# A change to a kernel

A Trainium2 kernel in Tile. Each change is traced through the code before it is run; then its result is given, and at the end why.

## The inputs

From the reference program:

~~~python
D_MODEL = 1024
BATCH = 1
SEQ = 512
DEPTH = 1
N_MIXERS = 4
CHUNK = 64
CONV_K = 5
PLE_DIM = 256
GDN_QK_HEADS = 8
GDN_V_HEADS = 16
GDN_HEAD_DIM = 128
GDN_KEY_WIDTH = GDN_QK_HEADS * GDN_HEAD_DIM
GDN_VAL_WIDTH = GDN_V_HEADS * GDN_HEAD_DIM
GDN_CONV_CH = 2 * GDN_KEY_WIDTH + GDN_VAL_WIDTH
GDN_IN = GDN_CONV_CH + GDN_VAL_WIDTH + 4 * GDN_V_HEADS
M2_D_INNER = 2 * D_MODEL
M2_HEAD_DIM = 64
M2_HEADS = M2_D_INNER // M2_HEAD_DIM
M2_GROUPS = 4
M2_HEADS_PER_GROUP = M2_HEADS // M2_GROUPS
M2_STATE = 128
M2_CONV_CH = M2_D_INNER + 2 * M2_GROUPS * M2_STATE
M2_IN = M2_D_INNER + M2_CONV_CH + 2 * M2_HEADS
HG_EXPAND = 128
HG_HEADS = D_MODEL // HG_EXPAND
HG_WIDTH = HG_HEADS * HG_EXPAND
HG_IN = 5 * HG_WIDTH
GLA_HEADS = 4
GLA_KEY_WIDTH = D_MODEL // 2
GLA_VAL_WIDTH = D_MODEL
GLA_K = GLA_KEY_WIDTH // GLA_HEADS
GLA_V = GLA_VAL_WIDTH // GLA_HEADS
GLA_GATE_RANK = 16
GLA_GATE_TEMP = 16.0
GLA_IN = 2 * GLA_KEY_WIDTH + 2 * GLA_VAL_WIDTH + 2 * GLA_GATE_RANK
~~~

## The kernel

This version passes the check below. Parts that the changes do not touch are left out, as marked.

~~~python
from contextlib import ExitStack
import concourse.bass as bass
import concourse.tile as tile
from concourse import mybir
from concourse._compat import with_exitstack
F32 = mybir.dt.float32
F32R = mybir.dt.float32r
BF16 = mybir.dt.bfloat16
I32 = mybir.dt.int32
AF = mybir.ActivationFunctionType
OP = mybir.AluOpType
AX = mybir.AxisListType
PSUM = bass.MemoryType.PSUM
P = 128
S = 512
D = 1024
KT = 8
NC_ = 4
NH = 16
NP = 8
ALPHA = 2.0 ** 0.25
# ... lines 22 to 31 left out
RA = 9
RB = 7
# ... lines 34 to 37 left out
R1 = 14
# ... lines 39 to 41 left out
TE = 'V'
# ... lines 43 to 45 left out
BK = 6
BW = 2
BNV = 4
BTH = 1
WDE = 'A'
NVE = 'A'
LAYE = 'V'
WU = 13
PE_ = ((0, 'l'), (1, 2, 3, 4, 5, 6, 7))
# ... lines 55 to 60 stand in the diff
    V, A, G, T = nc.vector, nc.scalar, nc.gpsimd, nc.tensor
    consts = ctx.enter_context(tc.tile_pool(name="consts", bufs=1, side="left"))
    psum = ctx.enter_context(tc.tile_pool(name="psum", bufs=2, space=PSUM))
    def PT(shape, tag):
        return psum.tile(shape, F32, name=tag, bufs=1 if tag in ("pmisc", "ps3") else 2)
    ENG = mybir.EngineType
# ... lines 67 to 70 left out
    x1p = ctx.enter_context(tc.tile_pool(name="x1p", bufs=1, side="left"))
    x1 = x1p.tile([P, NC_, D], F32, name="x1")
    lgp = x1p
    ROW = x1p.tile([P, 528], F32, name="ROW")
    DESC, Q1, IO256, IO512 = ROW[:, 0:8], ROW[:, 8:16], ROW[:, 16:272], ROW[:, 16:528]
    VAL = x1p.tile([P, 8, 3], F32, name="VAL")
    c1 = tr.enter_context(tc.tile_pool(name="c1", bufs=1, side="right"))
    cvw = c1.tile([P, 32, 5], F32, name="cvw")
    nc.sync.dma_start(cvw, a["conv_w"])
    V.tensor_scalar(cvw, cvw, 0.5, None, op0=OP.mult)
    nw = c1.tile([P, 1], F32, name="nw")
    nc.sync.dma_start(nw, a["norm_w"])
    V.tensor_scalar(nw, nw, 0.5, None, op0=OP.mult)
    negm = c1.tile([P, 2, P], F32, name="negm")
    V.tensor_scalar(negm[:, 0], LS, NEG, None, op0=OP.mult)
    V.tensor_scalar(negm[:, 1], US, NEG, None, op0=OP.mult)
    ab_pool = ctx.enter_context(tc.tile_pool(name="ab_pool", bufs=2, side="left"))
    big = tl.enter_context(tc.tile_pool(name="big", bufs=1, side="left"))
    wp = tl.enter_context(tc.tile_pool(name="wp", bufs=4, side="left"))
    sm = tr.enter_context(tc.tile_pool(name="sm", bufs=1, side="right"))
    wk = tr.enter_context(tc.tile_pool(name="wk", bufs=2, side="right"))
    hd = tr.enter_context(tc.tile_pool(name="hd", bufs=4, side="right"))
    gdnv = wk.tile([P, 2, 32], F32, name="r", bufs=3)
    nc.sync.dma_start(gdnv[:, 0], a["a_log"].to_broadcast([P, 32]))
    nc.sync.dma_start(gdnv[:, 1], a["dt_bias"].to_broadcast([P, 32]))
# ... lines 96 to 101 stand in the diff
    pz = psum.tile([P, S], F32, name="pin")
    for i in range(WU):
        T.matmul(pz, zw[:, 0:P], zw, start=(i == 0), stop=(i == WU - 1))
    xr2 = [ab_pool.tile([P, 4, S], F32, name="E") for _ in range(2)]
    xh = big.tile([P, KT, S], F32R, name="xh")
    xl = big.tile([P, KT, S], F32R, name="xl")
    wab = wp.tile([P, KT, 64], F32, name="wr", bufs=2)
    nc.sync.dma_start(wab, a["w_ab"])
    pab = psum.tile([P, NC_, 64], F32, name="pmisc", bufs=1)
    for kt in range(KT):
        xr = xr2[kt // 4][:, kt % 4]
        nc.sync.dma_start(xr, a["xT"][:, kt, :])
        A.activation(xh[:, kt], xr, AF.Copy)
        V.tensor_tensor(xl[:, kt], xr, xh[:, kt].bitcast(F32), op=OP.subtract)
        for c in range(NC_):
            T.matmul(pab[:, c, :], xr[:, c * P:(c + 1) * P], wab[:, kt, :],
                     start=(kt == 0 and c == 0), stop=(kt == KT - 1), skip_group_check=True)
    def sq(n, shape=(P, NC_, 32)):
        return sm.tile(list(shape), F32, name=n)
    def softplus(x, e, u, d):
        A.activation(e, x, AF.Abs)
        A.activation(e, e, AF.Exp, scale=-1.0)
        V.tensor_scalar(u, e, 2.0, None, op0=OP.add)
        V.reciprocal(u, u)
# ... lines 126 to 130 left out
        V.scalar_tensor_tensor(e, e, 1.0, u, op0=OP.add, op1=OP.mult)
        V.tensor_scalar(x, x, 0.0, None, op0=OP.max)
        V.scalar_tensor_tensor(x, e, 2.0, x, op0=OP.mult, op1=OP.add)
# ... lines 134 to 140 left out
    A.activation(nea, nea, AF.Exp)
# ... lines 142 to 146 left out
    for d in range(2):
        r = g.rearrange("p c (d h) -> p d c h", d=2)[:, d]
        for i, m in enumerate(((UI, LI), (LS, US), (ones, ones))):
# ... lines 150 to 168 left out
        A.activation(beta, lb, AF.Exp, scale=-1.0)
# ... lines 170 to 188 left out
    def after(ins, gate, sync=False):
        cls = mybir.DependencyClass.Sync if sync else mybir.DependencyClass.NoSync
        tc.add_manual_dep(ins.ins, gate.ins.name, mybir.DependencyInfo(cls, mybir.DependencyReason.DATA),
                          reason="order")
    def project(src, parts):
        ps = psum.tile([P, S], F32, name="pin")
# ... lines 195 to 212 left out
        A.activation(y, ps, AF.Copy, scale=cvw[:, m, 2:3])
# ... lines 214 to 219 left out
        V.scalar_tensor_tensor(y if dst is None else dst, th, 1.0, y, op0=OP.add, op1=OP.mult)
# ... lines 221 to 223 left out
        V.tensor_scalar(t.bitcast(I32), x.bitcast(I32), 1, None, op0=OP.arith_shift_right)
        V.tensor_scalar(y.bitcast(I32), t.bitcast(I32), -1.0, float(0x5F3759DF), op0=OP.mult, op1=OP.add)
        for _ in range(3):
# ... lines 227 to 230 left out
        V.tensor_scalar(t.bitcast(I32), x.bitcast(I32), 1, None, op0=OP.arith_shift_right)
        V.tensor_scalar(y.bitcast(I32), t.bitcast(I32), -1.0, float(0x5F3759DF), op0=OP.mult, op1=OP.add)
        V.tensor_scalar(x, x, -0.5, None, op0=OP.mult)
        for _ in range(3):
# ... lines 235 to 295 left out
    def pre(qt):
# ... lines 297 to 303 left out
        G.tensor_tensor(Nc, Nc, negb.to_broadcast([P, 32, 32]), op=OP.add)
        A.activation(Nc, Nc, AF.Exp)
        return Nc
    XS = x1[:, 1].rearrange("p (u i) -> p u i", u=32)
    def solve(qt):
# ... lines 309 to 324 left out
        X = XS
# ... lines 326 to 339 left out
    def lay(qt):
        Ec = x1[:, 2].rearrange("p (u i) -> p u i", u=32)
        Tc = x1[:, 0].rearrange("p (u i) -> p u i", u=32)
        X = XS
# ... lines 344 to 363 left out
    def build(qt, hf, Ec, T32, T64):
        EA = [ab_pool.tile([P, 8, 2, P], F32, name=n) for n in ("E", "AT")]
        E = [t[:, :, 0] for t in EA]
# ... lines 367 to 390 left out
        pq = psum.tile([P, 16, 32], F32, name="ps1")
# ... lines 392 to 398 left out
        for d in range(2):
            ds = slice(8 * d, 8 * d + 8)
# ... lines 401 to 405 left out
        pt = psum.tile([P, 16, 32], F32, name="ps1")
# ... lines 407 to 413 left out
        for d in range(2):
            ds = slice(8 * d, 8 * d + 8)
# ... lines 416 to 424 left out
        pq = psum.tile([P, 8, 64], F32, name="ps1")
# ... lines 426 to 430 left out
        A.activation(Q, pq, AF.Copy, scale=-1.0)
# ... lines 432 to 440 left out
    def steps(qt, hf):
        EA = eat[qt, hf]
# ... lines 443 to 457 left out
                        p1 = psum.tile([P, 2, 2, P], F32, name="ps1")
# ... lines 459 to 506 left out
    def finish(qt, get):
# ... lines 508 to 517 left out
        f = wk.tile([P, 2, NC_, 2], F32, name="ff")
# ... lines 519 to 523 left out
        for p in ps:
            oa = oacc[p]
            for e in range(2):
# ... lines 527 to 535 left out
                else:
                    oh, ol = get()[p][e]
# ... lines 538 to 543 left out
        A.activation(th, ps, AF.Tanh, scale=0.5)
        V.scalar_tensor_tensor(th, th, 1.0, ps, op0=OP.add, op1=OP.mult)
# ... lines 546 to 548 left out
    def fill():
        for h in range(8):
            o = wk.tile([P, S], F32, name="zs")
            nc.sync.dma_start(o, oz_dram[h])
            A.activation(ov[h][0], o, AF.Copy)
            V.tensor_tensor(ov[h][1], o, ov[h][0].bitcast(F32), op=OP.subtract)
            if h % 4 == 3:
                yield
        yc = None
        def back(m, yc):
# ... lines 559 to 564 left out
            V.scalar_tensor_tensor(x1[:, :, m * P:(m + 1) * P], xm, ALPHA, pt, op0=OP.mult, op1=OP.add)
        for m in range(8):
# ... lines 567 to 569 left out
            yc = wk.tile([P, S], F32, name="cv")
            A.activation(yc, ps, AF.Copy)
            yield
        back(7, yc)
    def weave(*streams):
        order = sorted(((lo + (hi - lo) * (i + 0.5) / n, k) for k, (n, _, _, lo, hi) in enumerate(streams)
                        for i in range(n)))
        for _, k in order:
            n, g, off, *_ = streams[k]
            if off:
                with tc.high_priority(off):
                    next(g, None)
            else:
                next(g, None)
        for n, g, *_ in streams:
            for _ in g:
                pass
    def projections(names):
        for w in names.split():
            {"k": do_k, "q": do_q, "v": do_v, "z": do_z, "n": norms, "b": lambda _: do_b()}[w[0]](int(w[1:]))
            yield
    def parts(f, items):
        for i in items:
            f(i)
            yield
    for _ in projections(P0):
        pass
    for _ in solve(0):
        pass
    sv = lay(0)
    weave((9, build(0, 0, *sv), 0, 0, 1), (len(P1.split()), projections(P1), 0, 0, 1))
    for k in range(8):
        qt, hf = k // 2, k % 2
        if hf == 1 and qt < 3:
            sv = lay(qt + 1)
        ws = [(8, steps(qt, hf), HSTEP, 0, 1)]
        if k < 7:
            ws.append((9, build((k + 1) // 2, (k + 1) % 2, *sv), HBUILD, 0, 1))
        if hf == 0 and qt:
            ws.append((2, finish(qt - 1, lambda: sink), 0, 0, 0.5))
        if k == 6:
            xs = [big.tile([P, KT, S], F32R, name=n) for n in ("xh", "xl")]
            ov = [tuple(t[:, h] for t in xs) for h in range(8)]
            for n in ("kcm", "qcm", "ktm"):
                ov.append(tuple(hd.tile([P, S], F32R, name=n, bufs=BK) for _ in range(2)))
            o2 = hd2.tile([P, 2, S], F32R, name="nv", bufs=BNV)
            ov.append((o2[:, 0], o2[:, 1]))
            sink = {4: ov[8:10], 5: ov[10:12]}
            fl = fill()
            ws.append((2, (next(fl) for _ in range(2)), 0, 0, 1))
        if k == 7:
            ws.append((F7, (next(fl) for _ in range(F7)), 0, 0, 1))
        if k in SK:
            ws.append((12, solve(SK.index(k) + 1), 0, SV, 1))
        if PK[k]:
            ws.append((len(PK[k].split()), projections(PK[k]), 0, 0, 1))
        weave(*ws)
    x1d = dramp.tile([S, D], F32, name="x1d")
    o4 = [tuple(hd.tile([P, S], F32R, name=n, bufs=BK) for n in t) for t in
          (("ktm", "ktm"), ("kcm", "qcm"), ("kcm", "qcm"), ("ktm", "ktm"))]
    w2 = [[ab_pool.tile([P, 2, D], F32R, name=n) for n in ("E", "AT")] for _ in range(2)]
    def split_w2():
        for h in range(4):
            for n in range(2):
                ns = slice(512 * n, 512 * n + 512)
                wr = wk.tile([P, 512], F32, name="dc", bufs=3)
                nc.sync.dma_start(wr, a["w_out2"][h, :, ns])
                wh, wl = (w[h // 2][:, h % 2, ns] for w in w2)
                A.activation(wh, wr, AF.Copy)
                G.tensor_tensor(wl, wr, wh.bitcast(F32), op=OP.subtract)
            yield
    wrg = wk.tile([P, KT, 38], F32, name="dc", bufs=3)
    nc.sync.dma_start(wrg, a["w_rt"])
    gwr = [wk.tile([P, KT, 36], F32, name="Q") for _ in range(2)]
    for i in range(2):
        V.tensor_tensor(gwr[i], wrg[:, :, 0:36], wrg[:, :, 36 + i:37 + i].to_broadcast([P, KT, 36]), op=OP.mult)
    gbT = lgp.tile([P, KT, 2], F32, name="gbT")
    V.tensor_copy(gbT, wrg[:, :, 36:38])
    psg = psum.tile([P, 2, 36], F32, name="ps3", bufs=1)
    for i in range(2):
        for kt in range(KT):
            T.matmul(psg[:, i], ones, gwr[i][:, kt], start=(kt == 0 and i == 0), stop=(kt == KT - 1),
# ... lines 652 to 677 left out
    ringa = rA.enter_context(tc.tile_pool(name="ringa", bufs=RA, side="left", reuse_waits="tile"))
    ringb = None
    turn = 0
    def ring(shape, dt=F32):
        nonlocal turn
        turn += 1
        return (ringa if (turn - 1) % (RA + RB) < RA else ringb).tile(shape, dt, name="w")
# ... lines 685 to 697 left out
        ps = [psum.tile([P, 512], F32, name="ps1" if c % 2 else "pin") for _ in range(2)]
# ... lines 699 to 704 left out
    def stats(c, ps):
        bs = wk.tile([P, 2, 6], F32, name="bs")
        for n in range(2):
            ns = slice(512 * n, 512 * n + 512)
            V.tensor_tensor(x1[:, c, ns], x1[:, c, ns], ps[n], op=OP.add)
        for n in range(2):
            V.bn_stats(bs[:, n], x1[:, c, 512 * n:512 * n + 512])
        mv = wk.tile([P, 2], F32, name="mv")
        V.bn_aggr(mv, bs)
        x, y, t, nm, ny = (wk.tile([P, 1], F32, name=n, bufs=4) for n in ("lx", "ly", "lt", "nm", "ny"))
        V.tensor_scalar(x, mv[:, 1:2], LN_EPS, None, op0=OP.add)
        rsqrt1(y, x, t)
        V.tensor_scalar(nm, mv[:, 0:1], -1.0, None, op0=OP.mult)
        V.tensor_tensor(ny, nm, y, op=OP.mult)
        return y, nm, ny
    def flip_rows(c):
        xT = []
        for n in range(2):
            pt = psum.tile([P, 4, P], F32, name="ps3" if n else "pmisc", bufs=1)
            for k in range(4):
                T.transpose(pt[:, k], x1[:, c, (4 * n + k) * P:(4 * n + k + 1) * P], ident)
            xT.append(wk.tile([P, 4, P], F32, name="zs" if n else "cv"))
            A.activation(xT[n], pt, AF.Copy)
        return xT
    def logits(c, xT, y, nm, _):
        pl = psum.tile([P, 36], F32, name="ps2")
        for kt in range(KT):
            T.matmul(pl, xT[kt // 4][:, kt % 4], gwr[0][:, kt], start=(kt == 0), stop=(kt == KT - 1))
        V.scalar_tensor_tensor(lg[:, c], gs[:, 0], nm, pl, op0=OP.mult, op1=OP.add)
        V.scalar_tensor_tensor(lg[:, c], lg[:, c], y, gs[:, 1], op0=OP.mult, op1=OP.add)
    def apply(c, y, nm, ny):
        A.activation(x1[:, c], x1[:, c], AF.Identity, bias=ny, scale=y)
    def store(c):
        stored.append(nc.sync.dma_start(x1d[c * P:(c + 1) * P, :], x1[:, c]))
    stored, ps, xT, mo = [], {}, {}, {}
    for i in range(NC_ + 3):
# ... lines 741 to 749 left out
        if i == NC_ - 1:
            wpj = ab_pool.tile([P, 2, D], F32, name="E")
            pT = ab_pool.tile([P, 2, S], F32, name="AT")
            for t, o, w, src in early_p:
                COPY[PCE](t[0](wpj, pT)[:, t[1], o:o + w], src)
    tr.close()
    ringb = rA.enter_context(tc.tile_pool(name="ringb", bufs=RB, side="left", reuse_waits="tile"))
    early = [load() for i in range(RA, R0)]
    for c in range(NC_):
        store(c)
        if R0 > RA:
# ... lines 761 to 769 stand in the diff
        for j in range(2):
            V.bn_stats(bs[:, j], src[:, j * 512:(j + 1) * 512])
        mv = pool.tile([P, 2], F32, name="mv", bufs=2)
        V.bn_aggr(mv, bs)
        x, y, t = (pool.tile([P, 1], F32, name=n, bufs=2) for n in ("lx", "ly", "lt"))
        V.tensor_scalar(x, mv[:, 1:2], LN_EPS, None, op0=OP.add)
        rsqrt1(y, x, t)
        V.scalar_tensor_tensor(dst, src, mv[:, 0:1], gb[:, 0], op0=OP.subtract, op1=OP.mult)
        V.scalar_tensor_tensor(dst, dst, y, gb[:, 1], op0=OP.mult, op1=OP.add)
    pj_d = dramp.tile([P, NC_, D], F32, name="pjd")
    def project_p(c):
        for n in range(2):
            ps = psum.tile([P, 512], F32, name="pin")
# ... lines 783 to 786 left out
            A.activation(pj, ps, AF.Copy)
            nc.sync.dma_start(pj_d[:, c, 512 * n:512 * n + 512], pj)
    t2 = ExitStack()
    ek = t2.enter_context(tc.tile_pool(name="ek", bufs=2, side="right", reuse_waits="tile"))
    rts = ExitStack()
    rt = rts.enter_context(tc.tile_pool(name="rt", bufs=1, side="right", reuse_waits="tile"))
    pjq = [ek.tile([P, 4, 512], F32, name="ws", bufs=WS) for _ in range(2)]
    IO32 = IO256[:, 0:32]
    def rtile(shape, name, dt=F32, pool=None):
        return (pool or rt).tile([P] + list(shape), dt, name=name)
    def flat(t):
        return t.rearrange("p k c -> p (k c)")
# ... lines 799 to 801 left out
    pre = rtile((1, 32), "pre")
    V.memset(pre[:, :, 0:8], 0.0)
    ohs = rtile((NC_ + 1, 32), "ohs", BF16)
    V.memset(ohs[:, NC_], 0.0)
    cq = per.tile([P, 8, NC_], F32, name="cq")
    cw = rtile((2, NC_), "cw", pool=per)
    def routing_engines():
        return tc.manual_schedule(engines={ENG.PE, ENG.DVE, ENG.Activation, ENG.Pool})
    fetched = []
    def fetch(q):
# ... lines 812 to 819 stand in the diff
    gl = lg[:, :, 0:4]
    elog = lg[:, :, 4:36].rearrange("p c (g e) -> p c e g", g=4)
    def first_max(src, n, nm, between=None):
        mx = rtile((NC_, 1), "mx" + nm)
        V.tensor_reduce(mx[:, :, 0], src, axis=AX.X, op=OP.max)
        oh = rtile((NC_, n), "oh" + nm)
        V.tensor_tensor(oh, src, mx.to_broadcast([P, NC_, n]), op=OP.is_equal)
        if between:
            between()
        V.tensor_tensor(oh, oh, DESC[:, None, 8 - n:8].to_broadcast([P, NC_, n]), op=OP.mult)
        km = rtile((NC_, 1), "km" + nm)
        V.tensor_reduce(km[:, :, 0], oh, axis=AX.X, op=OP.max)
        V.tensor_tensor(oh, oh, km.to_broadcast([P, NC_, n]), op=OP.is_equal)
        return mx, oh
    gm, ohg = first_max(gl, 4, "g")
    et = rtile((2, NC_, 32), "t32")[:, 0].rearrange("p c (e g) -> p c e g", g=4)
    V.tensor_tensor(et, elog, ohg[:, :, None, :].to_broadcast([P, NC_, 8, 4]), op=OP.mult)
    el = rtile((NC_, 8), "el")
    V.tensor_reduce(el, et, axis=AX.X, op=OP.add)
    m1, oh1 = first_max(el, 8, "1")
# ... lines 840 to 842 left out
    tq = rtile((2, NC_), "tq")
# ... lines 844 to 847 left out
    def place(dst, o, n):
        t8 = rtile((NC_, 8), "t8" + dst.name if hasattr(dst, "name") else "t8")
        V.tensor_tensor(t8[:, :, 0:n], o, IO32[:, None, 0:n].to_broadcast([P, NC_, n]), op=OP.mult)
        V.tensor_reduce(dst, t8[:, :, 0:n], axis=AX.X, op=OP.add)
    m2, oh2 = first_max(el, 8, "2", lambda: one_hot(0, oh1))
# ... lines 853 to 856 left out
    prk = PT([P, NC_ + 1, 32], "ps2")
    T.matmul(prk, cb[:, 0], ohs, start=True, stop=False, skip_group_check=True)
    for c in range(NC_):
        T.matmul(prk[:, c + 1:], cb[:, 1], ohs[:, c:c + 1].to_broadcast([P, NC_ - c, 32]),
# ... lines 861 to 863 left out
    place(tq[:, 0], oh1, 8)
    place(tq[:, 1], oh2, 8)
    place(tg[:, 0], ohg, 4)
    V.tensor_copy(tg[:, 1], tg[:, 0])
    ci = rtile((1, 32), "ci", I32)
    V.tensor_scalar(ci, prk[:, NC_:], 1.0, -1.0, op0=OP.max, op1=OP.add)
    t32 = rtile((2, NC_, 32), "t32")
    t32b = rtile((2, NC_, 32), "t32b")
    def of_token(r, tab, tmp):
        V.tensor_tensor(tmp, OH, tab[:, None].to_broadcast([P, 2, NC_, 32]), op=OP.mult)
        V.tensor_reduce(r, tmp, axis=AX.X, op=OP.add)
    rank = rtile((2, NC_), "rank")
    V.tensor_scalar(ci, ci, 5, None, op0=OP.arith_shift_right)
    V.tensor_tensor(t32, OH, prk[:, None, :NC_].to_broadcast([P, 2, NC_, 32]), op=OP.mult)
    V.tensor_copy(pre[:, :, 8:32], ci[:, :, 0:24])
    V.tensor_reduce(rank, t32, axis=AX.X, op=OP.add)
    V.tensor_add(pre[:, :, 16:24], pre[:, :, 16:24], pre[:, :, 8:16])
    ri = rtile((2, NC_), "ri", I32)
    V.tensor_copy(ri, rank)
    V.tensor_add(pre[:, :, 24:32], pre[:, :, 24:32], pre[:, :, 16:24])
    bi = rtile((2, 2, NC_), "bi", I32)
    V.tensor_scalar(bi[:, 0], ri, 5, None, op0=OP.arith_shift_right)
    V.tensor_scalar(bi[:, 1], ri, 31, None, op0=OP.bitwise_and)
    V.tensor_tensor(t32b, OH, pre[:, None].to_broadcast([P, 2, NC_, 32]), op=OP.mult)
    bf = rtile((2, 2, NC_), "bf")
    V.tensor_copy(bf, bi)
    b_, u_ = bf[:, 0], bf[:, 1]
    tpre = rtile((2, NC_), "tpre")
    V.tensor_reduce(tpre, t32b, axis=AX.X, op=OP.add)
    sel = rtile((2, NC_), "sel")
    V.scalar_tensor_tensor(sel, b_, 3.0, tpre, op0=OP.add, op1=OP.add)
    dsel = rtile((2, NC_), "dsel")
    V.tensor_sub(dsel, tg, sel)
    V.scalar_tensor_tensor(dsel, b_, 0.0, dsel, op0=OP.is_equal, op1=OP.mult)
    V.tensor_add(sel, sel, dsel)
    sec = rtile((2, NC_), "sec")
    V.tensor_scalar(sec, sel, 4.0, None, op0=OP.is_ge)
    sl = rtile((2, NC_), "sl")
    V.scalar_tensor_tensor(sl, sel, 32.0, u_, op0=OP.mult, op1=OP.add)
    main = rtile((2, NC_), "main")
    V.tensor_scalar(main, sel, 8.0, None, op0=OP.is_lt)
    col = rtile((2, NC_), "col")
    V.scalar_tensor_tensor(col, tq, 2.0, sec, op0=OP.mult, op1=OP.add)
    s128 = rtile((2, NC_), "s128")
    V.scalar_tensor_tensor(s128, sec, -128.0, sl, op0=OP.mult, op1=OP.add)
    V.scalar_tensor_tensor(col, col, 1.0, main, op0=OP.add, op1=OP.mult)
    def table(slot, col, nm, e):
        cols = rtile((8, 16), "cols")
        V.tensor_tensor(cols, IO32[:, None, 1:17].to_broadcast([P, 8, 16]),
                        flat(col)[:, :, None].to_broadcast([P, 8, 16]), op=OP.is_equal)
        B3 = rtile((8, 3, 16), "B3", BF16)
        e.tensor_tensor(B3, cols[:, :, None, :].to_broadcast([P, 8, 3, 16]),
                        VAL[:, :, :, None].to_broadcast([P, 8, 3, 16]), op=OP.mult)
        hot = rtile((8, P), "hot", BF16)
        V.tensor_tensor(hot, IO256[:, None, 0:P].to_broadcast([P, 8, P]),
                        flat(slot)[:, :, None].to_broadcast([P, 8, P]), op=OP.is_equal)
        ip = PT([P, 3, 16], "ps2")
        for n in range(8):
            T.matmul(ip, hot[:, n], B3[:, n], start=(n == 0), stop=(n == 7))
        pln = rtile((3, 16), "pln")
        V.tensor_copy(pln, ip)
# ... lines 925 to 949 stand in the diff
                    op=OP.is_ge)
    jr = rtile((8, 4), "jr")
    V.tensor_reduce(jr, jf, axis=AX.X, op=OP.add)
    jsel = per.tile([P, 8, 4], I32, name="jsel")
# ... lines 954 to 1032 stand in the diff
        xgT = ab_pool.tile([P, KT, 256], F32, name="AT")
        def part(k2):
            pt = PT([P, 2, 256], "pmisc" if k2 == 2 else "ps3")
            for i in range(2):
                for t in range(2):
                    T.transpose(pt[:, i, t * P:(t + 1) * P], xg[:, t, (2 * k2 + i) * P:(2 * k2 + i + 1) * P], ident)
            for i in range(2):
                kt = 2 * k2 + i
                A.activation(xgT[:, kt], pt[:, i], AF.Identity, scale=gbT[:, kt, 0:1], bias=gbT[:, kt, 1:2])
        return xgT, [lambda k2=k2: part(k2) for k2 in range(4)]
    def stage(w, js):
        ws = ek.tile([P, 4, 512], F32, name="ws", bufs=WS)
        for p in range(4):
            src = w[:, bass.ds(js[p], 1)]
            if ROLE[p] == ENG.DVE:
                V.tensor_copy(ws[:, p:p + 1], src)
# ... lines 1049 to 1060 stand in the diff
                     skip_group_check=True)
    def quad_js(q):
        v = nc.values_load_multi_w_load_instructions(jsel[0:1, q, 0:3], engines=[ENG.DVE], min_val=0, max_val=3)[1]
        return [*v, nc.values_load(jsel[0:1, q, 3:4], engines=[ENG.Activation], min_val=0, max_val=3)]
    def act(pg):
        h = ek.tile([P, 256], F32, name="h")
# ... lines 1067 to 1069 left out
    def flip_h(h):
# ... lines 1071 to 1074 left out
        A.activation(hT, pt, AF.Copy)
        return hT
    def up(q, xgT, js, ws, fill):
        pg = [PT([P, 512], "ps1" if q % 2 else "pin") for _ in range(2)]
        gu = ready[12 * q:12 * q + KT]
        h = []
        for kt in range(KT):
            w, s_ = gu[kt], ws
            if kt < KT - 1:
                ws = stage(gu[kt + 1], js)
            for t, m in enumerate((w, s_)):
                quad(pg[t], xgT[:, kt, t * P:(t + 1) * P], m, kt == 0, kt == KT - 1)
                if kt == KT - 1:
                    h.append(act(pg[t]))
# ... lines 1089 to 1095 stand in the diff
        oh = e2.tile([P, 2, 512], F32R, name="oh", bufs=1)
        for t in range(2):
            V.tensor_scalar(oh[:, t], IO512, gfm[:, 2 * q + t:2 * q + t + 1], None, op0=OP.is_equal)
# ... lines 1099 to 1107 stand in the diff
            ys.append(y)
        for n in range(2):
            py = [PT([P, 512], "ps2") for _ in range(2)]
            for f in range(2):
                k = 2 * n + f
                w, s_ = dn[k], ws
                if k < 3:
                    ws = stage(dn[k + 1], js)
                elif q < 7:
                    ws = stage(ready[12 * q + 12], jss[q + 1])
                quad(py[0], hT[0][:, f], w, f == 0, f == 1)
                quad(py[1], hT[1][:, f], s_, f == 0, f == 1)
                load()
                if q == 7 and k == 2:
                    fill.pop(0)()
# ... lines 1123 to 1129 stand in the diff
            for i in range(2):
                T.matmul(pc, oh[:, t, c * P:(c + 1) * P], y[:, t, i], start=(t + i == 0), stop=(t + i == 2))
        return pc
    def add(q, c, n, pc):
        ns = slice(512 * n, 512 * n + 512)
        V.scalar_tensor_tensor(z[:, c, ns], pc, cq[:, q, c:c + 1], z[:, c, ns], op0=OP.mult, op1=OP.add)
    def overflow(ot):
        nv_ = nc.values_load(ntot[0:1, 0:1], min_val=0, max_val=NL)
        xy, xt, w0, w1, w2_, oh = ot
        with tc.For_i(0, nv_, 1) as i:
# ... lines 1140 to 1148 stand in the diff
                                         in_offset=bass.IndirectOffsetOnAxis(ap=ii, axis=0))
            for n in range(2):
                pt = PT([P, 4, P], "pmisc")
                for k in range(4):
                    T.transpose(pt[:, k], xg[:, (4 * n + k) * P:(4 * n + k + 1) * P], ident)
                    kt = 4 * n + k
                    A.activation(xt[:, n, k * P:(k + 1) * P], pt[:, k], AF.Identity, scale=gbT[:, kt, 0:1],
                                 bias=gbT[:, kt, 1:2])
            pg = PT([P, 512], "ps2")
            for k4 in range(2):
                w = (w0, w1)[k4]
                for k in range(4):
                    kt = 4 * k4 + k
                    nc.sync.dma_start(w[:, k:k + 1], a["w_gu"][bass.ds(q, 1), kt, :, bass.ds(j, 1)]
                                      .rearrange("o p j f -> (o p) j f"))
                    T.matmul(pg, xt[:, k4, k * P:(k + 1) * P], w[:, k], start=(kt == 0), stop=(kt == KT - 1))
            hT = flip_h(act(pg))
            w = w2_
            for n in range(2):
                py = PT([P, 512], "ps2")
                for f in range(2):
                    k = 2 * n + f
                    nc.sync.dma_start(w[:, k:k + 1], a["w_dn"][bass.ds(q, 1), f, n, :, bass.ds(j, 1)]
                                      .rearrange("o p j f -> (o p) j f"))
                    T.matmul(py, hT[:, f], w[:, k], start=(f == 0), stop=(f == 1))
                (A.copy if n else V.tensor_copy)(y[:, 512 * n:512 * n + 512], py)
            for k in range(2):
                V.tensor_scalar(oh[:, k], IO512, ff[:, k:k + 1], None, op0=OP.is_equal)
            for c in range(NC_):
                for n in range(2):
                    ns = slice(512 * n, 512 * n + 512)
                    for k in range(2):
                        pc = PT([P, 512], "ps2")
# ... lines 1182 to 1188 stand in the diff
            pcs[c] = combine(oh, ys[n], c, "ps1" if c > 1 else "pin")
        for c in cs:
            add(7, c, n, pcs[c])
    def first():
        for c in range(FC):
            pcs[c] = combine(oh, ys[0], c, "ps1" if c > 1 else "pin")
    def between():
        nonlocal man
        for c in range(NC_):
            if c >= FC:
                pcs[c] = combine(oh, ys[0], c, "ps1" if c > 1 else "pin")
            add(7, c, 0, pcs[c])
        wgr.extend(w[:, i] for w in (ab_pool.tile([P, 2, D], F32, name="E"), *(ring([P, 2, D]) for _ in range(3)))
                   for i in range(2))
        lng2.append(ab_pool.tile([P, 2, D], F32, name="E"))
        def pe(kts):
            for kt in kts:
                if kt == "l":
                    nc.sync.dma_start(lng2[0], a["ln"][:, 2:4].to_broadcast([P, 2, D]))
# ... lines 1208 to 1210 left out
        ot = [ring(t) for t in ([P, 2, D], [P, 4, 512], [P, 4, 512], [P, 4, 512], [P, 4, 512], [P, 2, 512])]
# ... lines 1212 to 1215 left out
        xs.extend(ring([P, 2, KT, P], F32R) for _ in range(2))
        for w in (wgh, wgl):
            w.extend(t[:, i] for t in [ring([P, 2, D], F32R) for _ in range(4)] for i in range(2))
        split_wg(0)
    def split_wg(kt, e=None):
        A.activation(wgh[kt], wgr[kt], AF.Copy)
        (e or G).tensor_tensor(wgl[kt], wgr[kt], wgh[kt].bitcast(F32), op=OP.subtract)
    def norm(c, f=None):
        bs = per.tile([P, 2, 6], F32, name="bs", bufs=2)
        for n in range(2):
            V.bn_stats(bs[:, n], z[:, c, 512 * n:512 * n + 512])
        mv = per.tile([P, 2], F32, name="mv", bufs=2)
        V.bn_aggr(mv, bs)
        x, y, t = (per.tile([P, 1], F32, name=n, bufs=2) for n in ("lx", "ly", "lt"))
        V.tensor_scalar(x, mv[:, 1:2], LN_EPS, None, op0=OP.add)
        rsqrt1(y, x, t)
        for n in range(2):
            ns = slice(512 * n, 512 * n + 512)
            V.scalar_tensor_tensor(z[:, c, ns], z[:, c, ns], mv[:, 0:1], lng2[0][:, 0, ns], op0=OP.subtract, op1=OP.mult)
            V.scalar_tensor_tensor(z[:, c, ns], z[:, c, ns], y, lng2[0][:, 1, ns], op0=OP.mult, op1=OP.add)
    def flip(c, n):
# ... lines 1237 to 1239 left out
        ks = slice(4 * n, 4 * n + 4)
        A.activation(xs[c % 2][:, 0, ks], pt, AF.Copy)
        V.tensor_tensor(xs[c % 2][:, 1, ks], pt, xs[c % 2][:, 0, ks].bitcast(F32), op=OP.subtract)
    def gate_mm(c, pg, n, kt, o=0, w=512):
        h, l = xs[c % 2][:, 0], xs[c % 2][:, 1]
        for m, (x_, w_) in enumerate(((h, wgh), (h, wgl), (l, wgh))):
            T.matmul(pg[n][:, 0:w], x_[:, kt], w_[kt][:, 512 * n + o:512 * n + o + w], start=(kt == 0 and m == 0),
                     stop=(kt == KT - 1 and m == 2))
    def gate_out(c, n, pg, e, o=0, w=512):
        ns = slice(512 * n + o, 512 * n + o + w)
        sg = sgs[:, (2 * c + n) % 4, o:o + w]
        A.activation(sg, pg[n][:, 0:w], AF.Sigmoid)
        e.tensor_tensor(sg, sg, pj[c // 2][:, c % 2, ns], op=OP.mult)
        e.tensor_tensor(z[:, c, ns], z[:, c, ns], sg, op=OP.add)
        nc.sync.dma_start(out[c * P:(c + 1) * P, ns], z[:, c, ns])
    wgr, lng2, xs, wgh, wgl = [], [], [], [], []
    def in_order():
        m = tc.manual_schedule(engines={ENG.PE, ENG.DVE, ENG.Activation, ENG.Pool, ENG.SP})
        m.__enter__()
        return m
    xgT, parts = flip_x(xg.pop(0))
    for f in parts:
# ... lines 1262 to 1280 stand in the diff
        hT = []
        for x in h:
# ... lines 1283 to 1295 stand in the diff
    for i in range(2):
        nc.sync.dma_start(pj[i], pj_d[:, 2 * i:2 * i + 2])
    columns(1, (0,))
    split_wg(1)
    norm(0)
    split_wg(2)
    split_wg(3)
    for c in range(1, NC_):
        pcs[c] = combine(oh, ys[1], c, "ps1" if c > 1 else "pin")
    for n in range(2):
        flip(0, n)
    for kt in range(4, KT):
        split_wg(kt, SPE[kt - 4] == "V" and V)
    for c in range(NC_):
        pg = [PT([P, 512], "ps1" if c % 2 else "ps2") for _ in range(2)]
        order = [(n, kt) for n in range(2) for kt in range(KT)] if c else [(n, kt) for kt in range(KT) for n in range(2)]
        if c == 3:
            order = order[0:KT]
        for i, (n, kt) in enumerate(order):
# ... lines 1315 to 1319 left out
            if i == 7 and c:
                gate_out(c, 0, pg, V if c == 3 else G)
# ... lines 1322 to 1324 left out
        if c < 3:
            for n in range(1 if c else 0, 2):
                gate_out(c, n, pg, G)
    pe = pg[1], PT([P, 512], "pin")
    for m, o in enumerate((0, TC)):
        w = TC if m == 0 else 512 - TC
        for kt in range(KT):
# ... lines 1332 to 1334 left out
    t2.close()
    rA.close()
# ... lines 1337 to 1389 left out
~~~

## The check

Each version is built for the chip and then run in the instruction-level simulator with its race detector on. The run must end, and the outputs must be finite and agree with the reference within bounds. A version can fail by a data race, a semaphore race, a deadlock, NaN or inf, wrong values, a read of memory that it has not written, or a refusal by the build. The simulator fills memory that was never written with NaN and refuses most reads of bytes that still belong to an earlier tile. Tile gives a tile its slot at its first write; tiles of one tag take their slots in the order in which the code first writes them, while other ready work may be reordered; a deadlock over slots is found when the kernel is built.

## Change 1, to the kernel above

~~~diff
--- before.py
+++ after.py
@@ -55,6 +55,7 @@
 FC = 1
 PCE = 'A'
 TC = 256
+MQ = 7
 @with_exitstack
 def program(ctx: ExitStack, tc: tile.TileContext, a: dict, out: bass.AP):
     nc = tc.nc
@@ -96,6 +97,7 @@
     tr2 = ExitStack()
     hd2 = tr2.enter_context(tc.tile_pool(name="hd2", bufs=4, side="right"))
     dramp = ctx.enter_context(tc.tile_pool(name="dramp", bufs=1, space=bass.MemoryType.DRAM))
+    yd = dramp.tile([256 * MQ + 1, D], F32, name="yd")
     sol = tl.enter_context(tc.tile_pool(name="sol", bufs=1, side="left"))
     zw = wk.tile([P, S], BF16, name="cv")
     V.memset(zw, 0.0)
@@ -761,9 +763,6 @@
             after(stored[-1], early[-1])
     for i in range(max(RA, R0), R1):
         after(load(), stored[-1])
-    lng = ring([P, 4, 512])
-    after(nc.sync.dma_start(lng, a["ln"][:, 0:2].rearrange("o k (n w) -> o (k n) w", n=2).to_broadcast([P, 4, 512])),
-          stored[-1])
     per = ctx.enter_context(tc.tile_pool(name="per", bufs=1, side="right", reuse_waits="tile"))
     def layernorm(dst, src, gb, pool):
         bs = pool.tile([P, 2, 6], F32, name="bs", bufs=2)
@@ -812,8 +811,9 @@
         xg = ab_pool.tile([P, 2, D], F32, name="E")
         for t in range(2):
             i = nc.gpsimd.indirect_dma_start(out=xg[:, t], out_offset=None, in_=x1d[:, :],
-                                         in_offset=bass.IndirectOffsetOnAxis(ap=gim[:, 2 * q + t:2 * q + t + 1], axis=0))
-        fetched.append(i)
+                                         in_offset=bass.IndirectOffsetOnAxis(ap=gim[:, 2 * q + t:2 * q + t + 1], axis=0),
+                                         bounds_check=S - 1, oob_is_err=False)
+            fetched.append(i)
         return xg
     man = routing_engines()
     man.__enter__()
@@ -925,25 +925,32 @@
         gf = per.tile([P, 16], F32, name="gf" + nm)
         V.scalar_tensor_tensor(gf, pln[:, 1], 128.0, pln[:, 0], op0=OP.mult, op1=OP.add)
         gi = per.tile([P, 16], I32, name="gi" + nm)
-        V.tensor_copy(gi, gf)
-        def numbers():
-            yf = rtile((16,), "yf")
-            V.tensor_scalar(yf, pln[:, 2], 0.0, None, op0=OP.is_equal)
-            V.scalar_tensor_tensor(gf, yf, 1.0e5, gf, op0=OP.mult, op1=OP.add)
-            if nm == "o":
-                V.tensor_scalar(pln[:, 2], pln[:, 2], -1.0, 0.0, op0=OP.add, op1=OP.max)
-                V.scalar_tensor_tensor(gf, pln[:, 2], 512.0, gf, op0=OP.mult, op1=OP.add)
-        return gi, gf, numbers
+        if nm == "o":
+            V.tensor_copy(gi, gf)
+        yf = rtile((16,), "yf")
+        V.tensor_scalar(yf, pln[:, 2], 0.0, None, op0=OP.is_equal)
+        V.scalar_tensor_tensor(gf, yf, 1.0e5, gf, op0=OP.mult, op1=OP.add)
+        if nm == "o":
+            V.tensor_scalar(pln[:, 2], pln[:, 2], -1.0, 0.0, op0=OP.add, op1=OP.max)
+            V.scalar_tensor_tensor(gf, pln[:, 2], 512.0, gf, op0=OP.mult, op1=OP.add)
+        else:
+            V.tensor_copy(gi, gf)
+        return gi, gf, yf
     for c in range(NPJ[1], NPJ[2]):
         project_p(c)
-    gim, gfm, numbers = table(s128, col, "m", V if TE == "V" else G)
+    gim, gfm, yfm = table(s128, col, "m", V if TE == "V" else G)
     xg = [fetch(0)]
-    for i in range(R1, RA + RB - 1):
+    for i in range(R1, RA + RB):
         after(load(), fetched[0], True)
+    zer = rt.tile([P, 512], F32, name="zer")
+    G.memset(zer, 0.0)
+    after(nc.sync.dma_start(yd[256 * MQ:, :].rearrange("o (r e) -> o r e", e=512),
+                            zer[0:1, None, :].to_broadcast([1, 2, 512])), fetched[1], True)
+    for i in range(2 * MQ):
+        nc.sync.dma_start(yd[P * i:P * i + P, :].rearrange("p (r e) -> p r e", e=512),
+                          zer[:, None, :].to_broadcast([P, 2, 512]))
     for c in range(NPJ[2], NC_):
         project_p(c)
-    numbers()
-    A.activation(lng, lng, AF.Copy, scale=ALPHA)
     jf = t32.rearrange("p k c (i e) -> p (k c) i e", i=4)[:, :, :, 0:3]
     V.tensor_tensor(jf, IO32[:, None, 0:4, None].to_broadcast([P, 8, 4, 3]),
                     pre[:, 0].rearrange("p (g q) -> p q g", g=4)[:, :, None, 1:4].to_broadcast([P, 8, 4, 3]),
@@ -954,79 +961,101 @@
     V.tensor_copy(jsel, jr)
     ge = rtile((NC_, 4), "ge")
     V.tensor_tensor(ge, gl, gm.to_broadcast([P, NC_, 4]), op=OP.subtract)
-    e2 = rtile((NC_, 1), "e2")
-    V.tensor_sub(e2, m2, m1)
+    e2x = rtile((NC_, 1), "e2")
+    V.tensor_sub(e2x, m2, m1)
     A.activation(ge, ge, AF.Exp)
-    A.activation(e2, e2, AF.Exp)
+    A.activation(e2x, e2x, AF.Exp)
     NL = 16
-    lim = rtile((1, 32), "lim")
-    V.tensor_scalar(lim, pre, -32.0, 160.0, op0=OP.mult, op1=OP.add)
-    V.tensor_scalar(lim, lim, 32.0, None, op0=OP.max)
-    nb = rtile((1, 32), "nb")
-    V.tensor_sub(nb, prk[:, NC_:], lim)
-    nbi = rtile((1, 32), "nbi", I32)
-    V.tensor_scalar(nbi, nb, 0.0, 127.0, op0=OP.max, op1=OP.add)
-    V.tensor_scalar(nbi, nbi, 7, None, op0=OP.arith_shift_right)
-    V.tensor_copy(nb, nbi)
-    cum = rtile((2, 1, 32), "cum")
-    V.tensor_copy(cum[:, 0], nb)
-    for j in range(5):
-        s_, d_ = cum[:, j % 2], cum[:, 1 - j % 2]
-        o = 1 << j
-        V.tensor_copy(d_[:, :, :o], s_[:, :, :o])
-        V.tensor_add(d_[:, :, o:], s_[:, :, o:], s_[:, :, :32 - o])
-    inc = cum[:, 1]
-    exc = rtile((1, 32), "exc")
-    V.tensor_sub(exc, inc, nb)
     ntot = per.tile([P, 1], I32, name="ntot")
-    V.tensor_copy(ntot, inc[:, 0, 31:32])
-    tlim = rtile((2, NC_), "tlim")
-    of_token(tlim, lim.to_broadcast([P, NC_, 32]), t32)
-    texc = rtile((2, NC_), "texc")
-    of_token(texc, exc.to_broadcast([P, NC_, 32]), t32b)
-    V.tensor_sub(tlim, rank, tlim)
-    oi = rtile((2, 2, NC_), "bi", I32)
-    V.tensor_copy(oi[:, 0], tlim)
-    V.tensor_scalar(oi[:, 1], oi[:, 0], 127, None, op0=OP.bitwise_and)
-    V.tensor_scalar(oi[:, 0], oi[:, 0], 7, None, op0=OP.arith_shift_right)
-    of = rtile((2, 2, NC_), "bf")
-    V.tensor_copy(of, oi)
-    V.scalar_tensor_tensor(texc, texc, 1.0, of[:, 0], op0=OP.add, op1=OP.add)
-    V.scalar_tensor_tensor(texc, main, -1000.0, texc, op0=OP.mult, op1=OP.add)
-    gio, gfo, onumbers = table(of[:, 1], texc, "o", G)
-    onumbers()
-    hot = rtile((8, P), "hot", BF16).rearrange("p (i a) (b e) -> p i (a b) e", i=2, e=32)
-    le, l2 = hot[:, 0], hot[:, 1]
-    V.tensor_tensor(le, IO32[:, :NL, None].to_broadcast([P, NL, 32]), exc.to_broadcast([P, NL, 32]), op=OP.is_ge)
-    V.tensor_tensor(l2, IO32[:, :NL, None].to_broadcast([P, NL, 32]), inc.to_broadcast([P, NL, 32]), op=OP.is_lt)
-    V.tensor_mul(le, le, l2)
-    V.tensor_tensor(le, le, IO32[:, None, :].to_broadcast([P, NL, 32]), op=OP.mult)
-    ef = rtile((NL,), "ef")
-    V.tensor_reduce(ef, le, axis=AX.X, op=OP.add)
-    ei = rtile((NL,), "ei", I32)
-    V.tensor_copy(ei, ef)
     elist = per.tile([P, 2, NL], I32, name="elist")
-    V.tensor_scalar(elist[:, 0], ei, 7, None, op0=OP.bitwise_and)
-    V.tensor_scalar(elist[:, 1], ei, 3, None, op0=OP.arith_shift_right)
-    gp = rtile((NC_, 1), "gp")
-    V.tensor_reduce(gp[:, :, 0], ge, axis=AX.X, op=OP.add)
-    den = rtile((NC_, 1), "den")
-    V.scalar_tensor_tensor(den, e2, 1.0, gp, op0=OP.add, op1=OP.mult)
-    V.reciprocal(cw[:, 0], den[:, :, 0])
-    V.tensor_mul(cw[:, 1], cw[:, 0], e2[:, :, 0])
-    gid = rtile((2, NC_), "gid")
-    V.scalar_tensor_tensor(gid, tq, 256.0, sl, op0=OP.mult, op1=OP.add)
-    V.scalar_tensor_tensor(gid, gid, 1.0, main, op0=OP.add, op1=OP.mult)
-    sq_ = rtile((8, 8), "sq_")
-    V.tensor_tensor(sq_, flat(gid)[:, None, :].to_broadcast([P, 8, 8]),
-                    Q1[:, :, None].to_broadcast([P, 8, 8]), op=OP.subtract)
-    c8 = rtile((2, 8, 8), "c8")
-    V.tensor_scalar(c8[:, 0], sq_, 0.0, None, op0=OP.is_ge)
-    V.scalar_tensor_tensor(c8[:, 0], sq_, 256.0, c8[:, 0], op0=OP.is_lt, op1=OP.mult)
-    V.tensor_tensor(c8[:, 1], c8[:, 0], flat(cw)[:, None, :].to_broadcast([P, 8, 8]), op=OP.mult)
-    V.tensor_add(cq, c8[:, 1, :, 0:4], c8[:, 1, :, 4:8])
+    rows_w = per.tile([P, 16], I32, name="rows_w")
+    rows_r = per.tile([P, 2, NC_], I32, name="rows_r")
+    lists = []
+    def later():
+        V.scalar_tensor_tensor(yfm, yfm, 1.0e5, VAL[:, 0, 0:1].to_broadcast([P, 16]), op0=OP.mult, op1=OP.add)
+        V.scalar_tensor_tensor(rows_w, IO32[:, 0:16], 128.0, yfm, op0=OP.mult, op1=OP.add)
+        gp = rtile((NC_, 1), "gp")
+        V.tensor_reduce(gp[:, :, 0], ge, axis=AX.X, op=OP.add)
+        lim = rtile((1, 32), "lim")
+        V.tensor_scalar(lim, pre, -32.0, 160.0, op0=OP.mult, op1=OP.add)
+        V.tensor_scalar(lim, lim, 32.0, None, op0=OP.max)
+        nb = rtile((1, 32), "nb")
+        V.tensor_sub(nb, prk[:, NC_:], lim)
+        yield
+        den = rtile((NC_, 1), "den")
+        V.scalar_tensor_tensor(den, e2x, 1.0, gp, op0=OP.add, op1=OP.mult)
+        V.reciprocal(cw[:, 0], den[:, :, 0])
+        V.tensor_mul(cw[:, 1], cw[:, 0], e2x[:, :, 0])
+        gid = rtile((2, NC_), "gid")
+        V.scalar_tensor_tensor(gid, tq, 256.0, sl, op0=OP.mult, op1=OP.add)
+        V.scalar_tensor_tensor(gid, gid, 1.0, main, op0=OP.add, op1=OP.mult)
+        yield
+        NQ = 8 - MQ
+        sq_ = rtile((8, 8), "sq_")
+        V.tensor_tensor(sq_[:, 0:NQ], flat(gid)[:, None, :].to_broadcast([P, NQ, 8]),
+                        Q1[:, MQ:, None].to_broadcast([P, NQ, 8]), op=OP.subtract)
+        c8 = rtile((2, 8, 8), "c8")
+        V.tensor_scalar(c8[:, 0, 0:NQ], sq_[:, 0:NQ], 0.0, None, op0=OP.is_ge)
+        V.scalar_tensor_tensor(c8[:, 0, 0:NQ], sq_[:, 0:NQ], 256.0, c8[:, 0, 0:NQ], op0=OP.is_lt, op1=OP.mult)
+        V.tensor_tensor(c8[:, 1, 0:NQ], c8[:, 0, 0:NQ], flat(cw)[:, None, :].to_broadcast([P, NQ, 8]), op=OP.mult)
+        V.tensor_add(cq[:, MQ:], c8[:, 1, 0:NQ, 0:4], c8[:, 1, 0:NQ, 4:8])
+        yield
+        no = rtile((2, NC_), "rk_")
+        V.tensor_scalar(no, gid, 0.0, 1.0e5, op0=OP.is_equal, op1=OP.mult)
+        V.scalar_tensor_tensor(no, gid, -1.0, no, op0=OP.add, op1=OP.add)
+        V.tensor_scalar(rows_r, no, 256.0 * MQ, None, op0=OP.min)
+        nbi = rtile((1, 32), "nbi", I32)
+        V.tensor_scalar(nbi, nb, 0.0, 127.0, op0=OP.max, op1=OP.add)
+        V.tensor_scalar(nbi, nbi, 7, None, op0=OP.arith_shift_right)
+        V.tensor_copy(nb, nbi)
+        yield
+        cum = rtile((2, 1, 32), "cum")
+        V.tensor_copy(cum[:, 0], nb)
+        for j in range(5):
+            s_, d_ = cum[:, j % 2], cum[:, 1 - j % 2]
+            o = 1 << j
+            V.tensor_copy(d_[:, :, :o], s_[:, :, :o])
+            V.tensor_add(d_[:, :, o:], s_[:, :, o:], s_[:, :, :32 - o])
+            if j % 2:
+                yield
+        inc = cum[:, 1]
+        exc = rtile((1, 32), "exc")
+        V.tensor_sub(exc, inc, nb)
+        V.tensor_copy(ntot, inc[:, 0, 31:32])
+        yield
+        tlim = rtile((2, NC_), "tlim")
+        of_token(tlim, lim.to_broadcast([P, NC_, 32]), t32)
+        yield
+        texc = rtile((2, NC_), "texc")
+        of_token(texc, exc.to_broadcast([P, NC_, 32]), t32b)
+        yield
+        V.tensor_sub(tlim, rank, tlim)
+        oi = rtile((2, 2, NC_), "bi", I32)
+        V.tensor_copy(oi[:, 0], tlim)
+        V.tensor_scalar(oi[:, 1], oi[:, 0], 127, None, op0=OP.bitwise_and)
+        V.tensor_scalar(oi[:, 0], oi[:, 0], 7, None, op0=OP.arith_shift_right)
+        of = rtile((2, 2, NC_), "bf")
+        V.tensor_copy(of, oi)
+        V.scalar_tensor_tensor(texc, texc, 1.0, of[:, 0], op0=OP.add, op1=OP.add)
+        V.scalar_tensor_tensor(texc, main, -1000.0, texc, op0=OP.mult, op1=OP.add)
+        yield
+        lists.extend(table(of[:, 1], texc, "o", G))
+        yield
+        hot = rtile((8, P), "hot", BF16).rearrange("p (i a) (b e) -> p i (a b) e", i=2, e=32)
+        le, l2 = hot[:, 0], hot[:, 1]
+        V.tensor_tensor(le, IO32[:, :NL, None].to_broadcast([P, NL, 32]), exc.to_broadcast([P, NL, 32]), op=OP.is_ge)
+        V.tensor_tensor(l2, IO32[:, :NL, None].to_broadcast([P, NL, 32]), inc.to_broadcast([P, NL, 32]), op=OP.is_lt)
+        yield
+        V.tensor_mul(le, le, l2)
+        V.tensor_tensor(le, le, IO32[:, None, :].to_broadcast([P, NL, 32]), op=OP.mult)
+        yield
+        ef = rtile((NL,), "ef")
+        V.tensor_reduce(ef, le, axis=AX.X, op=OP.add)
+        ei = rtile((NL,), "ei", I32)
+        V.tensor_copy(ei, ef)
+        V.tensor_scalar(elist[:, 0], ei, 7, None, op0=OP.bitwise_and)
+        V.tensor_scalar(elist[:, 1], ei, 3, None, op0=OP.arith_shift_right)
     man.__exit__(None, None, None)
-    rts.close()
     z = x1
     ROLE = (ENG.DVE, ENG.DVE, ENG.DVE, ENG.Activation)
     def flip_x(xg):
@@ -1049,12 +1078,14 @@
             else:
                 A.activation(ws[:, p:p + 1], src, AF.Copy)
         return ws
-    def residual():
-        for c in range(NC_):
-            for n in range(2):
-                ns = slice(512 * n, 512 * n + 512)
-                G.tensor_tensor(x1[:, c, ns], x1[:, c, ns], lng[:, n], op=OP.mult)
-                G.tensor_tensor(x1[:, c, ns], x1[:, c, ns], lng[:, 2 + n], op=OP.add)
+    def residual(lng):
+        def part(c, n, k):
+            z_ = z[:, c, 512 * n:512 * n + 512]
+            if k:
+                V.scalar_tensor_tensor(z_, lng[:, 2 + n], ALPHA, z_, op0=OP.mult, op1=OP.add)
+            else:
+                V.scalar_tensor_tensor(z_, lng[:, n], ALPHA, z_, op0=OP.mult, op1=OP.mult)
+        return [lambda c=c, n=n, k=k: part(c, n, k) for c in range(NC_) for n in range(2) for k in range(2)]
     def quad(ps, l, w, first, last):
         for j in range(4):
             T.matmul(ps[32 * j:32 * j + 32], l[:, 32 * j:32 * j + 32], w[:, j], start=first, stop=last,
@@ -1089,7 +1120,7 @@
             load()
             if kt == 3 and q < 7:
                 jss.append(quad_js(q + 1))
-            if fill:
+            for _ in range(-(-len(fill) // (KT - kt))):
                 fill.pop(0)()
         return h
     def slots(q):
@@ -1099,9 +1130,14 @@
         return oh
     def down(q, hT, js, ws, fill, ys):
         dn = ready[12 * q + KT:12 * q + 12]
+        if q < MQ:
+            yr = ab_pool.tile([P, 2, D], F32, name="AT")
         def split(n, py):
-            y = (ab_pool.tile([P, 2, 2, 512], F32R, name="AT") if n else
-                 e2.tile([P, 2, 2, 512], F32R, name="y", bufs=1))
+            if q < MQ:
+                for t in range(2):
+                    A.activation(yr[:, t, 512 * n:512 * n + 512], py[t], AF.Copy)
+                return
+            y = (ab_pool if n else e2).tile([P, 2, 2, 512], F32R, name="AT" if n else "y")
             for t in range(2):
                 A.activation(y[:, t, 0], py[t], AF.Copy)
                 V.tensor_tensor(y[:, t, 1], py[t], y[:, t, 0].bitcast(F32), op=OP.subtract)
@@ -1123,7 +1159,21 @@
             split(n, py)
             if fill and q < 7:
                 fill.pop(0)()
+        for t in range(2 if q < MQ else 0):
+            nc.gpsimd.indirect_dma_start(
+                out=yd[:, :], out_offset=bass.IndirectOffsetOnAxis(ap=rows_w[:, 2 * q + t:2 * q + t + 1], axis=0),
+                in_=yr[:, t], in_offset=None, bounds_check=256 * MQ - 1, oob_is_err=False)
         return ws
+    def collect():
+        gs_ = [ab_pool.tile([P, 2, D], F32, name="E") for _ in range(2)] + [ring([P, 2, D]) for _ in range(2)]
+        for c in range(NC_):
+            for k in range(2):
+                nc.gpsimd.indirect_dma_start(
+                    out=gs_[c][:, k], out_offset=None, in_=yd[:, :],
+                    in_offset=bass.IndirectOffsetOnAxis(ap=rows_r[:, k, c:c + 1], axis=0))
+        def part(c, k):
+            V.scalar_tensor_tensor(z[:, c], gs_[c][:, k], cw[:, k, c:c + 1], z[:, c], op0=OP.mult, op1=OP.add)
+        return [lambda c=c, k=k: part(c, k) for c in range(NC_) for k in range(2)]
     def combine(oh, y, c, tag):
         pc = PT([P, 512], tag)
         for t in range(2):
@@ -1140,9 +1190,9 @@
             q = nc.values_load(elist[0:1, 0, bass.ds(i, 1)], min_val=0, max_val=7)
             j = nc.values_load(elist[0:1, 1, bass.ds(i, 1)], min_val=0, max_val=3)
             ii = per.tile([P, 1], I32, name="ii")
-            V.tensor_copy(ii, gio[:, bass.ds(i, 1)])
+            V.tensor_copy(ii, lists[0][:, bass.ds(i, 1)])
             ff = per.tile([P, 2], F32, name="ff")
-            V.tensor_copy(ff[:, 0:1], gfo[:, bass.ds(i, 1)])
+            V.tensor_copy(ff[:, 0:1], lists[1][:, bass.ds(i, 1)])
             V.tensor_scalar(ff[:, 1:2], ff[:, 0:1], -512.0, None, op0=OP.add)
             xg, y = xy[:, 0], xy[:, 1]
             nc.gpsimd.indirect_dma_start(out=xg, out_offset=None, in_=x1d[:, :],
@@ -1182,7 +1232,6 @@
                         T.matmul(pc, oh[:, k, c * P:(c + 1) * P], y[:, ns], start=True, stop=True)
                         V.scalar_tensor_tensor(z[:, c, ns], pc, cw[:, k, c:c + 1], z[:, c, ns], op0=OP.mult,
                                                op1=OP.add)
-    e2 = t2.enter_context(tc.tile_pool(name="e2", bufs=1, side="right", reuse_waits="tile"))
     pcs = {}
     def columns(n, cs):
         for c in cs:
@@ -1262,19 +1311,35 @@
         f()
     xg.append(fetch(1))
     jss = [quad_js(0)]
-    fill = []
+    rest = later()
+    lng = None
     for q in range(8):
         if q == 0:
             man = in_order()
         js = jss[q]
         if q == 0:
             ws = stage(ready[0], js)
+        fill = []
+        if q < 2:
+            fill = [lambda: next(rest, None) for _ in range(8)]
+        elif q == 2:
+            for _ in rest:
+                pass
+            rts.close()
+            e2 = t2.enter_context(tc.tile_pool(name="e2", bufs=1, side="right", reuse_waits="tile"))
+            lng = e2.tile([P, 4, 512], F32, name="y")
+            nc.sync.dma_start(lng, a["ln"][:, 0:2].rearrange("o k (n w) -> o (k n) w", n=2).to_broadcast([P, 4, 512]))
+        elif q < 7:
+            fill = res_parts[:4]
+            del res_parts[:4]
+        if q == 2:
+            res_parts = residual(lng)
+        if q == 7:
+            fill = collect()
         h = up(q, xgT, js, ws, fill)
         parts = []
         if q < 6:
             xg.append(fetch(q + 2))
-        if q == 0:
-            residual()
         if q < 7:
             xgT, parts = flip_x(xg.pop(0))
         ws = stage(ready[12 * q + KT], js)
@@ -1283,13 +1348,12 @@
             hT.append(flip_h(x))
             if parts:
                 parts.pop(0)()
-        oh = slots(q)
+        if q >= MQ:
+            oh = slots(q)
         ys = []
         if q == 7:
             parts = [first]
         ws = down(q, hT, js, ws, parts, ys)
-        fill = [lambda q=q, c=c, n=n, y=y, oh=oh: add(q, c, n, combine(oh, y, c, "ps1" if q % 2 else "pin"))
-                for n, y in enumerate(ys) for c in range(NC_)]
     between()
     pj = [ring([P, 2, D]) for _ in range(2)]
     sgs = ek.tile([P, 4, 512], F32, name="ws", bufs=WS)
~~~

### Trace

1. The diff in order.
 - `MQ = 7`. DRAM tile `yd` has 256*7+1 = 1793 rows of 1024 fp32.
 - The ring tile `lng` and its DMA go.
 - `fetch` gains `bounds_check=S - 1, oob_is_err=False` and appends both gathers to `fetched`.
 - `table` adds 1e5 to empty slots before the integer copy for "m", and after it for "o". It returns `yf`.
 - One more initial load; `zer` (2 KiB, pool `rt`) zeroes `yd` in 15 DMAs.
 - `e2` becomes `e2x`. Routing remainder moves into generator `later`, with `rows_w`, `rows_r`, `lists`. `rt` closes at q=2.
 - `residual` becomes 16 Vector parts.
 - `down` for q<7 evacuates to `yr` (tag AT) and scatters to `yd`; q=7 keeps the one-hot path.
 - `collect` gathers into two E tiles and two ring tiles.
 - `overflow` reads `lists`; the pool `e2` opens at q=2.

2. `yd` initialisation. i=0 zeroes rows 0..127, i=7 rows 896..1023, i=13 rows 1664..1791; `yd[256 * MQ:, :]` is row 1792. All 1793 rows are written. Each row takes [2,512] from `zer`, written by `G.memset(zer, 0.0)`. `fetch(0)` appends two entries, so `fetched[1]` exists. This closes.

3. Do scatter and gather rows agree? `cols` compares against `IO32[:, None, 1:17]` with `col = tq*2+sec+1`, so slot column 2q+t holds quad q, half t. `rows_w = IO32*128 + p + 1e5*empty`: q=0,t=0 gives p; q=3,t=1 gives 896+p; q=6,t=1 gives 1664+p. `gid-1 = 256*tq + sl` gives the same numbers. The fill of `VAL` and `IO256` is left out; their use in `gf` and in the slot comparison fits partition number and zero-based iota. Empty slots exceed 1791 and are dropped. In `rows_r`, gid=0 becomes 99999 and min gives 1792; q=7 rows 1792..2047 also become 1792, the zero row. That closes the double-count question, as q=7 is added only by `add(7, ...)` with `cq[:, 7:]`.

4. Generator trips. There are 13 yields: after `nb`, `gid`, `cq`, `nb` again, j=1, j=3, `ntot`, `tlim`, `texc`, `of`, `lists`, the compares and the product. q=0 makes 8 calls and q=1 makes 8, so the body ends in q=1. `rows_w` is written in the first call, before the q=0 scatter. `yfm` is used there, before table "o" takes tag `yf` again. `prk` is last read in that call, before q=0's `py` tiles want both ps2 slots. `ip` for "o" comes at the third call of q=1, after q=0's `py` readers. No cycle appears.

5. AT slots (2). First writes run xgT0, xgT1, yr0, xgT2, yr1. yr0 needs xgT0 free, which it is after `up(0)`; xgT2 needs xgT1 or yr0 free, and xgT1 is free after `up(1)`; yr1 needs the other of the two, and yr0's scatter is already in the Pool queue. Two flip parts run in the `flip_h` loop and two in `down`. E slots: `fetch(7)` is issued at q=5 and flipped at q=6, so both are free for `collect` at q=7. This closes.

6. Ring. With 16 initial loads and 12 per quad, all 96 are issued before q=7. `collect` takes turns 96 and 97, both in `ringa`, where the q=6 tiles are consumed. The two extra turns move one `wgh` tile into `ringa`. Counting live tiles: three `wgr`, `wgl[0]`, two `pj`, `wgl[2]` make 7; `split_wg(3)` frees one; by `split_wg(6)` the peak is 8 of 9, if `ot` is finished. The lines around `ot` are left out. No shortage is shown.

7. `lng` under tag "y" is [P,4,512], 8 KiB, the same as the q=7 `y`. Parts run 4 per quad in q=3,4,5,6, making 16, multiply before add for each (c,n). It is free before q=7 writes `y`. `rts.close()` precedes `e2`, and tile release waits order the lng DMA after rt readers.

8. Does every row of `xg` get written? Earlier, an empty slot had `pln` = 0, so index 0 and row 0 of `x1d` was fetched. Now `V.scalar_tensor_tensor(gf, yf, 1.0e5, gf, ...)` runs before `V.tensor_copy(gi, gf)` for "m", so an empty slot's index is 100000. With `bounds_check=S - 1` = 511 and `oob_is_err=False`, that row moves nothing.

9. Are there empty slots? There are 512 tokens times 2 choices = 1024 pairs, against 8*256 = 2048 slots. At least 1024 are empty on every input.

10. Who writes those rows of `xg` otherwise? `xg = ab_pool.tile([P, 2, D], F32, name="E")` is followed only by two gathers; no memset or copy touches it. The E slots formerly held `w2` halves and `wpj`, so skipped rows hold an earlier tile's bytes.

11. Are they read? `T.transpose(pt[:, i, t * P:(t + 1) * P], xg[:, t, ...], ident)` reads all 128 partitions, empty rows included. The Trainium skill describes the PE transpose as a matmul against identity, so this is a real read of every partition. Later masking protects only results: scatter drops those rows and q=7's one-hot is zero there. Neither prevents the read. Stale finite bytes would give right values for live columns, so on values alone the version could survive; under the stated check, which refuses most such reads, likely a read of another tile's bytes is refused. It first occurs when `flip_x(xg.pop(0))` runs for quad 0.

12. Weighing. Row arithmetic, slot reuse and the generator hold on the printed lines. The remaining fault is certain on every schedule: skipped gather rows in `xg` are transposed while still holding old data. The doubt is whether the simulator counts the whole gather destination as written by the instruction. The forecast is a refused read of unwritten or stale bytes.

Verdict before the run: it reads memory that it has not written, or goes out of bounds (chance of passing: 37 in 100).

### Result

The version passed the check. It also gave the right result on a Trainium2 chip.

## Why change 1 passed

A near version was refused by the build:

~~~text
ValueError: Not enough space for pool "sol" with 3.125 kb per partition, max_allocated=0 in MemoryType.SB. There was 2.125 kb per partition left
  Pool allocated at kernel.py:103
  line 1452, in kernel: program(tc, aps, out)
~~~

From that version to this one:

~~~diff
--- before.py
+++ after.py
@@ -99,6 +99,4 @@
     dramp = ctx.enter_context(tc.tile_pool(name="dramp", bufs=1, space=bass.MemoryType.DRAM))
     yd = dramp.tile([256 * MQ + 1, D], F32, name="yd")
-    zer = c1.tile([P, 256], F32, name="zer")
-    G.memset(zer, 0.0)
     sol = tl.enter_context(tc.tile_pool(name="sol", bufs=1, side="left"))
     zw = wk.tile([P, S], BF16, name="cv")
@@ -605,10 +603,4 @@
     for k in range(8):
         qt, hf = k // 2, k % 2
-        for i in range(2 * k, min(2 * k + 2, 2 * MQ)):
-            nc.sync.dma_start(yd[P * i:P * i + P, :].rearrange("p (r e) -> p r e", e=256),
-                              zer[:, None, :].to_broadcast([P, 4, 256]))
-        if k == 7:
-            nc.sync.dma_start(yd[256 * MQ:, :].rearrange("o (r e) -> o r e", e=256),
-                              zer[0:1, None, :].to_broadcast([1, 4, 256]))
         if hf == 1 and qt < 3:
             sv = lay(qt + 1)
@@ -822,5 +814,5 @@
                                          in_offset=bass.IndirectOffsetOnAxis(ap=gim[:, 2 * q + t:2 * q + t + 1], axis=0),
                                          bounds_check=S - 1, oob_is_err=False)
-        fetched.append(i)
+            fetched.append(i)
         return xg
     man = routing_engines()
@@ -951,4 +943,11 @@
     for i in range(R1, RA + RB):
         after(load(), fetched[0], True)
+    zer = rt.tile([P, 512], F32, name="zer")
+    G.memset(zer, 0.0)
+    after(nc.sync.dma_start(yd[256 * MQ:, :].rearrange("o (r e) -> o r e", e=512),
+                            zer[0:1, None, :].to_broadcast([1, 2, 512])), fetched[1], True)
+    for i in range(2 * MQ):
+        nc.sync.dma_start(yd[P * i:P * i + P, :].rearrange("p (r e) -> p r e", e=512),
+                          zer[:, None, :].to_broadcast([P, 2, 512]))
     for c in range(NPJ[2], NC_):
         project_p(c)
~~~

The tightest place is space. Pool `sol` opens while `c1`, `wk`, `hd`, `wp` and others are open. The near version held `zer = c1.tile([P, 256], F32, name="zer")` in `c1`: 256 × 4 = 1024 bytes per partition. The message says `sol` needs 3.125 kb and 2.125 kb is left, a shortfall of exactly 1 kb. That is the size of `zer`.

The line that prevents this is `zer = rt.tile([P, 512], F32, name="zer")`. It takes 2 KiB, but in `rt`, which opens after `tr.close()`; the zeroing DMAs move out of the `for k in range(8)` loop with it. The deciding rule, that a pool must fit beside the pools still open, comes from the message.

The other risk is the gather that skips rows. Empty slots get 1e5, above `bounds_check=S - 1`, and the transposes still read all of `xg`. The pass shows that the checker accepted this. Likely it counts the gather's whole destination as written; no run isolates it. Results stay right if the leftover bytes are finite: the scatter drops empty rows through `rows_w`, and for the last quad `oh` is zero there. Row 1792 of `yd` is zeroed explicitly, so pairs with no main slot add zero.

The trace in hindsight. Step 11 went wrong. It said that "a read of another tile's bytes is refused" and applied this to rows that `oob_is_err=False` skips. It assumed that written bytes are tracked per gathered row, and step 12 called the fault "certain on every schedule", which the pass refutes, while leaving that same point in doubt. Steps 8 to 10 count correctly: 2048 slots, 1024 pairs. Step 11's own observation, that dead rows reach no result, was the printed evidence for right values; the granularity of the tracking is a checker rule that no printed line gives.

Step 1 names the pool of `zer`, but no step weighed its space against the pools open beside it. `c1` open at `sol`, against `rt` opened after `tr.close()`, was there to compare, though the free total was not printed.

Step 6 speaks of "two extra turns". The ring tile `lng` is gone, so the net shift is one. Its conclusion that one `wgh` tile moves into `ringa` still holds: zero-based turn 112, and 112 mod 16 is 0. The 13 yields of step 4 recount correctly.

To carry over. When a constant buffer is added, check which pools are open beside it for its whole life, since 1 KiB in an early pool can refuse a later one. For a gather that skips out-of-range rows, follow whether the leftover bytes are finite and whether the dead rows reach a result, separately from how the checker marks the destination.
